# A change to a kernel

A Trainium2 kernel in raw Bass. Each change is traced through the code before it is run; then its result is given, and at the end why.

## The inputs

From the reference program:

~~~python
D_MODEL = 2048
BATCH = 1
SEQ = 256
DEPTH = 1
GRID_W = 64
CTX_LEN = 256
RWKV_HEADS = 16
RWKV_HEAD_DIM = 64
RWKV_WIDTH = RWKV_HEADS * RWKV_HEAD_DIM
DECAY_LORA = 96
ICL_LORA = 96
GATE_LORA = 64
RWKV_GN_EPS = 64e-5
GLA_HEADS = 4
GLA_KEY_DIM = 128
GLA_VAL_DIM = 256
GLA_QK_WIDTH = GLA_HEADS * GLA_KEY_DIM
GLA_V_WIDTH = GLA_HEADS * GLA_VAL_DIM
GLA_GATE_LORA = 16
GLA_TAU = 16.0
GLA_CHUNK = 64
GLA_NORM_EPS = 1e-5
D_FF_RAW = -(-8 * D_MODEL // 3)
D_FF = -(-D_FF_RAW // 256) * 256
NORM_EPS = 1e-6
RWKV_SPLITS = (RWKV_WIDTH, RWKV_WIDTH, RWKV_WIDTH, DECAY_LORA, DECAY_LORA, ICL_LORA, ICL_LORA, GATE_LORA)
GLA_SPLITS = (GLA_QK_WIDTH, GLA_QK_WIDTH, GLA_V_WIDTH, GLA_V_WIDTH, GLA_GATE_LORA, GLA_GATE_LORA)
RWKV_IN = sum(RWKV_SPLITS)
MIX_IN = RWKV_IN + sum(GLA_SPLITS)
N_IN = MIX_IN + 2 * D_MODEL
kernel_name = 'hybrid_rwkv7_gla_gated_dit_block'
~~~

The reference program's inputs, by name, type and shape:

~~~text
x: float32 [1, 256, 2048]
c: float32 [1, 2048]
ctx: float32 [1, 256, 2048]
c_ctx: float32 [2048]
ada_w: float32 [1, 2048, 12288]
ada_b: float32 [1, 12288]
norm_pre_mix: float32 [1, 2048]
norm_post_mix: float32 [1, 2048]
norm_pre_ffn: float32 [1, 2048]
norm_post_ffn: float32 [1, 2048]
w_in: float32 [1, 2048, 10720]
shift_mu: float32 [1, 3520]
rwkv_w0: float32 [1, 2, 1024]
rwkv_w2: float32 [1, 2, 96, 1024]
rwkv_a0: float32 [1, 2, 1024]
rwkv_a2: float32 [1, 2, 96, 1024]
rwkv_g2: float32 [1, 64, 1024]
rwkv_k_k: float32 [1, 1024]
rwkv_k_a: float32 [1, 1024]
rwkv_r_k: float32 [1, 16, 64]
rwkv_ln_g: float32 [1, 1024]
rwkv_ln_b: float32 [1, 1024]
w_rwkv_up: float32 [1, 1024, 2048]
gla_alpha_up: float32 [1, 2, 16, 512]
gla_alpha_b: float32 [1, 2, 512]
gla_norm_g: float32 [1, 1024]
w_gla_up: float32 [1, 1024, 2048]
w_out: float32 [1, 2048, 2048]
ffn_w_gate: float32 [1, 2048, 5632]
ffn_w_up: float32 [1, 2048, 5632]
ffn_w_down: float32 [1, 5632, 2048]
~~~

## The kernel

This version passes the check below. Parts that the changes do not touch are left out, as marked.

~~~python
import math
from contextlib import ExitStack
import concourse.bass as bass
from concourse import mybir
D = 2048
SEQ = 256
CTX = 256
GRID_W = 64
GRID_H = SEQ // GRID_W
RH, RD = 16, 64
RW = RH * RD
LORA = 96
GLORA = 64
GH, GK, GV = 4, 128, 256
GQW, GVW = GH * GK, GH * GV
GLR = 16
FF = 5632
P = 128
# ... lines 19 to 22 left out
PAIRS = RW // P
C = 64
# ... lines 25 to 56 left out
KH = 8
# ... lines 58 to 63 left out
def hybrid_block(nc, A, out):
# ... lines 65 to 98 left out
    with top:
# ... lines 100 to 120 left out
        class Ring:
# ... lines 122 to 154 left out
            def split_hi(self, act, m, t, w=TILE, extra=0):
                s = m % self.R
                act.wait_ge(self.landed[s], landings(t, self.landed_before + 16 * extra))
                if not (isinstance(t, int) and t < self.S):
                    act.wait_ge(self.used, t - self.S + 1)
# ... lines 160 to 184 left out
        def bodies(eng, n, body, peel):
            first = 1 if peel else 0
# ... lines 187 to 226 left out
def phase_inputs(nc, A, env):
# ... lines 228 to 248 left out
        q, at = COL[name], 0
# ... lines 250 to 282 left out
    with ExitStack() as st:
        prow = alloc(st, "prow", [P, PROWS, P])
        xt = alloc(st, "xt", [P, 2, D])
# ... lines 286 to 306 left out
        with nc.Block() as block:
# ... lines 308 to 330 left out
            def _(sp):
                for n, (to, src) in enumerate(tokens):
                    sp.dma_start(to, src).then_inc(s_xt[n], 16)
# ... lines 334 to 393 left out
            def _(act):
                act.wait_ge(s_const, 1)
                for tile, row, n, w, src in pieces:
                    act.dma_start(prow[row:row + n, tile, 0:w], src).then_inc(s_prow, 16)
# ... lines 398 to 494 left out
def phase_w_in(nc, A, env):
# ... lines 496 to 506 left out
    with ExitStack() as st:
# ... lines 508 to 532 left out
        with nc.Block() as block:
            @block.sync
            def _(sp):
                def body(seg, i, before, prev):
                    for m in range(4):
                        src = w[:, KH * (m % 2):KH * (m % 2) + KH, bass.ds(i * 512 + (seg[0] + 256 * (m // 2)), 256)]
                        ring.load(sp, src, m, tile_no(i, 4, m + 4 * before), (KH, 256))
# ... lines 540 to 644 left out
            def _(pe):
                def body(seg, i, before, prev):
                    ts = slice(0, TOK)
                    for g in range(2):
                        if not start(i, before):
                            pe.wait_ge(s_evac, i * 2 + (2 * before + g - 1))
                        for q in range(2):
                            m = 2 * g + q
                            ring.wait_split(pe, m, tile_no(i, 4, m + 4 * before))
                            s = m % ring.S
# ... lines 655 to 667 left out
                for n, wide in enumerate(LORA_WIDE):
# ... lines 669 to 671 left out
                    for k in range(KT):
                        at = slice(k * wide, (k + 1) * wide)
                        last = mm3(pe, pp[n % 2][0:wide, 0:TOK], ring.hi[:, t % ring.S, at],
                                   ring.lo[:, t % ring.S, at], h_hi[:, k, :], h_lo[:, k, :], k == 0, k == KT - 1)
                    last.then_inc(ring.used, 1)
LATE_STEPS = {0: [(1, 0, 0, cg) for cg in range(2)],
# ... lines 678 to 681 left out
LATE_ORDER = [(k0 + per * i, cg + step * i) for n, seg in enumerate(W_IN_SEGMENTS) for i in range(seg[1] // 2)
              for per, k0, step, cg in LATE_STEPS[n]]
class LateModulation:
# ... lines 685 to 696 left out
    def steps(self, seg, i, lo, hi, back=0):
        key = W_IN_SEGMENTS.index(seg)
        c = len(LATE_STEPS[key])
        for j in range(lo, min(hi, c)):
            per, kk, step, cg = LATE_STEPS[key][j]
            t, kk = self.base[key] + j - c * back, kk - per * back
            if isinstance(i, int):
                yield 0, 0, i * c + t, i * per + kk, cg + step * i
# ... lines 705 to 725 left out
class Gates:
# ... lines 727 to 734 left out
    def begin(self, st, env, tag, first, tiles, banks):
        alloc, sem = env["alloc"], env["sem"]
        self.first, self.tiles, self.banks = first, tiles, banks
# ... lines 738 to 744 left out
    def load(self, eng, t):
        if t >= 2:
            eng.wait_ge(self.used, t - 1)
        at = MIX_IN + P * (self.first + t)
        eng.dma_start(self.raw[:, t % 2].rearrange("p (k n) -> p k n", k=KT), self.w[:, :, at:at + P])\
           .then_inc(self.landed[t % 2], 16)
    def multiply(self, pe, at, count):
        for m in range(at, at + count):
            t, k = m // KT, m % KT
            nb = len(self.banks)
            if k == 0:
                if t >= nb:
                    pe.wait_ge(self.copied, t - nb + 1)
                pe.wait_ge(self.landed[t % 2], 16 * ((self.first + t) // 2 + 1))
# ... lines 759 to 762 left out
    def copy(self, act, t):
# ... lines 764 to 767 left out
        act.activation(self.stage[:, s], self.banks[t % len(self.banks)][:, 0:SEQ], ACT.Copy).then_inc(self.copied, 1)
    def store(self, eng, t):
        eng.wait_ge(self.copied, t + 1)
        eng.dma_start(self.px[T_GATE + self.first + t, :, CTX:], self.stage[:, t % self.STAGES])\
# ... lines 772 to 775 left out
def phase_rwkv_pre(nc, A, out, env):
# ... lines 777 to 802 left out
    with ExitStack() as st:
# ... lines 804 to 833 left out
        lead, per = 32, (KT * gates.tiles - 32) // PAIRS
        def finished(j):
            return [t for t in range(gates.tiles) if lead + per * j < KT * (t + 1) <= lead + per * (j + 1)]
        with nc.Block() as block:
# ... lines 838 to 921 left out
            def _(act):
                act.wait_ge(s_lx, 80)
                for n in range(5):
                    act.activation(lmid[:, n], lpad[:, n, :, 1:SEQ + 1], ACT.Copy,
# ... lines 926 to 931 left out
                def middle(j):
# ... lines 933 to 936 left out
                    for n, m in enumerate((PAIRS + j, 2 * PAIRS + j)):
                        act.activation(mid[:, b, n], pad[:, b, n, :, 1:SEQ + 1], ACT.Copy,
                                       scale=one_minus_mu[:, m:m + 1])
                    act.activation(rmid[:, b, :], rpad[:, b, 1:SEQ + 1], ACT.Copy, scale=one_minus_mu[:, j:j + 1])\
                       .then_inc(s_mk, 1)
                def gate(j):
# ... lines 943 to 945 left out
                    act.activation(post[:, j % 2, 1, :], pgate, ACT.Copy).then_inc(s_post, 1)
# ... lines 947 to 1058 left out
def phase_rwkv_scan(nc, A, out, env, y_sum, yb, raw):
    alloc, psum, sem = (env[k] for k in ("alloc", "psum", "sem"))
    shared_d, r_d, dir_d, yb_d = (env[k] for k in ("shared_d", "r_d", "dir_d", "yb_d"))
    U8 = PAIRS
    GROW = 5
    names = {}
    def sm(name, d):
        if (name, d) not in names:
            names[name, d] = sem(f"s_{name}_{'fb'[d]}")
        return names[name, d]
    with ExitStack() as st:
        masks = alloc(st, "masks", [P, 2, 3 + GROW, C])
        half_eye = alloc(st, "half_eye", [P, U8, C])
        g = alloc(st, "b_gla", [P, U8, SEQ])
        eye = env["ident"]
        def pair_of(name, shape, dt=f32):
            return [alloc(st, f"{name}_{x}", [P] + shape, dt) for x in "fb"]
        kkv = pair_of("kkv", [2, U8, C])
        rc = pair_of("rc", [U8, C])
        ldr = pair_of("ldr", [3, U8, C])
        b = pair_of("b", [U8, C])
        e2 = pair_of("e2", [U8, C + 1])
        es = pair_of("es", [U8, C])
        q12 = pair_of("q12", [U8, 2, C])
        first = pair_of("first", [U8, C])
        grown = pair_of("grown", [U8, C])
        turned = pair_of("turned", [U8, C])
        step = pair_of("step", [U8, C])
        cross = pair_of("cross", [U8, C])
        xt = pair_of("xt", [U8, C])
        t2r2 = pair_of("t2r2", [U8, 2, C])
        t2, r2 = [[t[:, :, n, :] for t in t2r2] for n in range(2)]
        r1 = pair_of("r1", [U8, C])
        rhs = pair_of("rhs", [U8, C])
        vt = pair_of("vt", [U8, C])
        s1t = pair_of("s1t", [U8, C])
        s2t = pair_of("s2t", [U8, C])
        u = pair_of("u", [U8, C])
        S = pair_of("S", [U8, C])
        e_end = pair_of("e_end", [U8])
        keep = alloc(st, "keep", [P, U8 * C])
        refs = alloc(st, "refs", [P, 2])
        pa = [psum(st, f"pa{d}", 2 * U8 * C) for d in range(2)]
        pb = [psum(st, f"pb{d}", 2 * U8 * C) for d in range(2)]
        BANK = 512
        gates = env["gates"].begin(st, env, "s", 2 * KT - Gates.SCAN, Gates.SCAN,
                                   [pb[1][:, n * BANK:(n + 1) * BANK] for n in range(2)])
        STRICT, INCL, LOWER, LEVEL = range(4)
        HEAD = [slice(0, C), slice(C, P)]
        def flat(t):
# ... lines 1109 to 1114 stand in the diff
            return over_units(masks[:, d, n, :])
        def narrow(p, part=0):
            at = part * (BANK // 2)
            return p[:].rearrange("p (b x) -> p b x", b=2)[:, :, at:at + BANK // 2].rearrange("p b (u c) -> p b u c", c=C)
        def paired(p):
            return p[:].rearrange("p (u q c) -> p u q c", q=2, c=C)
# ... lines 1121 to 1132 stand in the diff
        HALVES = [(c, d) for c in range(NCH) for d in range(2)]
        def latent(c):
            return c >= CTX // C
        def first_latent(c):
            return c == CTX // C
        def adds(c):
            return c >= NCH - 2
        def at_token(c, d):
            return (c - 4) * C if d == 0 else (LAST - c) * C
        def run(step):
            def go(name, at, *which):
                if at and name in step:
                    step[name](*at, *which)
            go("prepare", HALVES[0])
            for n in range(len(HALVES) + 2):
                d = n % 2
                now = HALVES[n] if n < len(HALVES) else None
                last = HALVES[n - 2] if n >= 2 else None
                lev = HALVES[n - 1] if 1 <= n <= len(HALVES) else None
                ahead = HALVES[n + 1] if n + 1 < len(HALVES) else None
                early = now and latent(now[0]) and last
                go("grow", lev, 0)
                go("stage", lev, 1)
                go("rhs", last)
                go("prepare1", now)
                go("grow", lev, 1)
                go("stage", lev, 2)
                go("u", last)
                go("prepare2", now)
                go("grow", lev, 2)
                go("stage", lev, 3)
                if early:
                    go("prepare", ahead)
                go("output", last)
                go("prepare3", now)
                go("state", last)
                go("ends", now)
                go("grow", lev, 3)
                go("stage", lev, 4)
                go("scores1", now)
                go("scores2", now)
                go("grow", lev, 4)
                go("close", lev)
                go("open", now)
                go("tokens", now)
                go("flips", now)
                if not early:
                    go("prepare", ahead)
                go("inverse", lev)
        with nc.Block() as block:
            @block.sync
            def _(sp):
                for c, d in HALVES:
                    at = c * C if d == 0 else (LAST + 4 - c if latent(c) else LAST - 4 - c) * C
                    if c:
                        for n in ("q1", "b", "s2tr"):
                            sp.wait_ge(sm(n, d), c)
                    sp.dma_start(ldr[d][:].rearrange("p a u t -> p (a u) t"), dir_d[d, :, :, at:at + C])\
                      .then_inc(sm("in", d), 16)
# ... lines 1192 to 1200 left out
                    if latent(c):
# ... lines 1202 to 1207 left out
            def _(dve):
                dve.memset(keep[:], 1.0).then_inc(sm("init", 0), 1)
                dve.wait_ge(sm("init", 0), 1)
                dve.memset(keep[:].rearrange("p (u c) -> p u c", u=U8)[:, :, 0:1], 0.0).then_inc(sm("init", 0), 1)
                for n, v in ((0, REF), (1, -REF)):
                    dve.memset(refs[:, n:n + 1], v).then_inc(sm("init", 0), 1)
                for h in range(2):
                    own = eye[HEAD[h], HEAD[h]]
                    dve.tensor_scalar(half_eye[HEAD[h]], own.unsqueeze(1).broadcast_to([C, U8, C]), 0.5, None, ALU.mult).then_inc(sm("init", 0), 1)
                    for t in cross + first:
                        dve.tensor_copy(t[HEAD[h]], own.unsqueeze(1).broadcast_to([C, U8, C])).then_inc(sm("init", 0), 1)
# ... lines 1219 to 1223 left out
                def prepare(c, d):
# ... lines 1225 to 1228 left out
                    dve.tensor_tensor_scan(out=flat(b[d])[:, rev], data0=keep[:],
                                           data1=ldr[d][:, 0].rearrange("p u c -> p (u c)")[:, rev], initial=0.0,
                                           op0=ALU.mult, op1=ALU.add).then_inc(sm("b", d), 1)
                def prepare1(c, d):
                    dve.wait_ge(sm("es", d), c + 1)
                    dve.tensor_tensor(ldr[d][:, 1:3], ldr[d][:, 1:3], es[d][:].unsqueeze(1).broadcast_to([P, 2, U8, C]),
                                      ALU.mult).then_inc(sm("s12", d), 1)
                def prepare2(c, d):
# ... lines 1237 to 1240 left out
                    dve.tensor_tensor(q12[d][:, :, 0, :], kkv[d][:, 0], decays(d, 1), ALU.mult).then_inc(sm("q1", d), 1)
                def prepare3(c, d):
                    if not latent(c):
# ... lines 1244 to 1247 left out
                    dve.tensor_tensor(q12[d][:, :, 1, :], rc[d][:], decays(d, 0), ALU.mult).then_inc(sm("q2", d), 1)
                def turn(c, d, l, src):
                    dve.transpose(turned[d][:], src).then_inc(sm("turned", d), 1)
                    dve.wait_ge(sm("turned", d), c * GROW + (l + 1))
                    dve.tensor_tensor(quads(step[d][:]), quads(turned[d][:]), mask(LEVEL + l, d), ALU.mult)\
                       .then_inc(sm("step", d), 1)
                def stage(c, d, l):
                    dve.wait_ge(sm("step", d), c * GROW + l)
                    dve.wait_ge(sm("level", d), c * GROW + l)
                    turn(c, d, l, narrow(level(d, l - 1)))
                def scores1(c, d):
                    if c:
                        dve.wait_ge(sm("level", d), c * GROW)
# ... lines 1261 to 1263 left out
                    dve.copy_predicated(quads(first[d][:]), mask(LOWER, d).bitcast(mybir.dt.uint32), narrow(pb[d]))\
                       .then_inc(sm("first", d), 1)
                def scores2(c, d):
                    n = 2 if latent(c) else 1
                    dve.wait_ge(sm("t2r2", d), c + 1)
                    dve.tensor_tensor(t2r2[d][:, :, 0:n, :], paired(pa[d])[:, :, 0:n, :],
                                      masks[:, d, STRICT:STRICT + n, :].unsqueeze(1).broadcast_to([P, U8, n, C]), ALU.mult)\
                       .then_inc(sm("t2", d), 1)
                    if latent(c):
                        dve.wait_ge(sm("r1s", d), c - 3)
                        dve.tensor_tensor(quads(r1[d][:]), narrow(pb[d]), mask(INCL, d), ALU.mult)\
                           .then_inc(sm("r1", d), 1)
                def close(c, d):
                    low, high = (32, 0) if d else (0, 32)
                    dve.wait_ge(sm("grown", d), c * GROW + GROW)
                    if c:
                        dve.wait_ge(sm("k", d), c)
                    for h in range(2):
                        dve.transpose(cross[d][64 * h + low:64 * h + low + 32, :, high:high + 32],
                                      grown[d][64 * h + high:64 * h + high + 32, :, low:low + 32])\
                           .then_inc(sm("cross", d), 1)
                def open_(c, d):
                    dve.wait_ge(sm("first", d), c + 1)
                    if c:
                        dve.wait_ge(sm("step", d), c * GROW)
                    turn(c, d, 0, first[d][:])
                def inverse(c, d):
                    dve.wait_ge(sm("k", d), c + 1)
                    dve.scalar_tensor_tensor(out=quads(xt[d][:]), in0=narrow(pa[d]), scalar=0.5,
                                             in1=quads(half_eye[:]), op0=ALU.mult, op1=ALU.add)\
                       .then_inc(sm("inverse", d), 1)
                def state(c, d):
# ... lines 1296 to 1302 stand in the diff
                       .then_inc(sm("S", d), 1)
                def output(c, d):
                    if not adds(c):
                        return
# ... lines 1307 to 1313 stand in the diff
            def _(act):
                act.wait_ge(sm("init", 0), 16)
                def prepare(c, d):
                    act.wait_ge(sm("b", d), c + 1)
                    if c:
                        act.wait_ge(sm("s12", d), c)
                    act.activation(es[d][:], b[d][:], ACT.Exp, bias=refs[:, 1:2], scale=-1.0).then_inc(sm("es", d), 1)
                    if c:
                        act.wait_ge(sm("q1", d), c)
                    if latent(c) and not first_latent(c):
                        act.wait_ge(sm("q2", d), c - 4)
                    act.activation(decays(d, 0), b[d][:], ACT.Exp, bias=refs[:, 0:1]).then_inc(sm("e2", d), 1)
                def ends(c, d):
                    last = 0 if d else C - 1
                    if c:
                        act.wait_ge(sm("S", d), c)
                    act.activation(e_end[d][:].unsqueeze(2), b[d][:, :, last:last + 1], ACT.Exp).then_inc(sm("e_end", d), 1)
                    if (c, d) == (0, 0):
                        gates.copy(act, 0)
                def output(c, d):
                    if not latent(c) or adds(c):
# ... lines 1335 to 1341 stand in the diff
                def flips(c, d):
                    act.wait_ge(sm("s1tr", d), c + 1)
                    act.activation(quads(s1t[d][:]), narrow(pa[d]), ACT.Copy).then_inc(sm("s1t", d), 1)
                    act.wait_ge(sm("s2tr", d), c + 1)
                    act.activation(quads(s2t[d][:]), narrow(pb[d]), ACT.Copy).then_inc(sm("s2t", d), 1)
                def stage(c, d, l):
                    act.wait_ge(sm("turned", d), c * GROW + (l + 1))
                    act.activation(quads(grown[d][:]), narrow(level(d, l - 1)), ACT.Copy).then_inc(sm("grown", d), 1)
                    if (c, d, l) == (0, 0, 4):
                        gates.copy(act, 1)
                def close(c, d):
                    act.wait_ge(sm("level", d), c * GROW + GROW)
                    act.activation(quads(grown[d][:]), narrow(level(d, GROW - 1)), ACT.Copy).then_inc(sm("grown", d), 1)
                def rhs_copy(c, d):
                    act.wait_ge(sm("rhs", d), c + 1)
                    act.activation(quads(rhs[d][:]), narrow(pb[d]), ACT.Copy).then_inc(sm("rhsc", d), 1)
                def u_step(c, d):
                    act.wait_ge(sm("u", d), c + 1)
                    act.activation(quads(u[d][:]), narrow(pa[d]), ACT.Copy).then_inc(sm("uc", d), 1)
                run(dict(prepare=prepare, ends=ends, output=output,
                         tokens=tokens, flips=flips, stage=stage, close=close, rhs=rhs_copy, u=u_step))
            @block.gpsimd
            def _(pool):
                for t in S:
                    pool.memset(t[:], 0.0).then_inc(sm("cleared", 0), 1)
                pool.wait_ge(sm("gla_in", 0), 16)
                pool.tensor_copy(yb[:, 0], g[:]).then_inc(sm("gla_hi", 0), 1)
                pool.wait_ge(sm("gla_hi", 0), 1)
                pool.tensor_tensor(yb[:, 1], g[:], b32(yb[:, 0]), ALU.subtract).then_inc(sm("gla_lo", 0), 1)
                pool.wait_ge(sm("gla_lo", 0), 1)
            @block.tensor
            def _(pe):
# ... lines 1374 to 1382 stand in the diff
                    pe.wait_ge(sm("q1", d), c + 1)
                    pe.wait_ge(sm("s12", d), c + 1)
                    if c:
                        pe.wait_ge(sm("rhsc", d), c)
                    if latent(c) and not first_latent(c):
                        if adds(c - 1):
                            pe.wait_ge(sm("ysum", d), 1)
# ... lines 1390 to 1396 stand in the diff
                    n = 2 if latent(c) else 1
                    if c:
                        pe.wait_ge(sm("sadd", d), c)
# ... lines 1400 to 1417 stand in the diff
                    pe.wait_ge(sm("first", d), c + 1)
                    if latent(c):
                        pe.wait_ge(sm("r1", d), c - 3)
                    turn_all(pb, kkv[d][:, 1], d).then_inc(sm("vtr", d), 1)
                def flips(c, d):
                    pe.wait_ge(sm("t2", d), c + 1)
                    turn_all(pa, ldr[d][:, 1], d).then_inc(sm("s1tr", d), 1)
                    pe.wait_ge(sm("vt", d), c + 1)
                    turn_all(pb, ldr[d][:, 2], d).then_inc(sm("s2tr", d), 1)
                def grow(c, d, l):
                    if (c, d) == (0, 0) and l < 4:
                        gates.multiply(pe, KT + 4 * l, 4)
                    pe.wait_ge(sm("step", d), c * GROW + (l + 1))
                    if l:
                        pe.wait_ge(sm("grown", d), c * GROW + l)
                    if l == 0:
# ... lines 1434 to 1449 stand in the diff
                    pe.wait_ge(sm("t2", d), c + 1)
# ... lines 1451 to 1468 stand in the diff
                        return
# ... lines 1470 to 1483 stand in the diff
                        return
# ... lines 1485 to 1496 stand in the diff
GLA_COPY = {4: 6, 8: 8, 13: 10}
def phase_gla(nc, A, out, env):
    alloc, psum, sem, col, px = (env[k] for k in ("alloc", "psum", "sem", "col", "px"))
    ident, ones, yb_d = (env[k] for k in ("ident", "ones", "yb_d"))
    BT = SEQ // P
    LEVELS = 8
    VT = GVW // P
    ORDER = [(l, d) for l in range(LEVELS) for d in range(2)]
    (s_w, s_lx, s_q, s_k, s_v, s_g, s_zero, s_z, s_zc, s_abs, s_exp, s_ln, s_la, s_b, s_qp, s_kp, s_vp, s_vt, s_vtc,
     s_be, s_bx, s_kc, s_kt, s_ktc, s_S, s_Sc, s_qb, s_qbm, s_diff, s_e, s_Q, s_K, s_att, s_sel, s_sel2, s_o, s_oc,
# ... lines 1507 to 1519 left out
    with ExitStack() as st:
# ... lines 1521 to 1530 left out
        vt = alloc(st, "g_vt", [P, 2 * BT, GVW])
# ... lines 1532 to 1537 left out
        S = [alloc(st, f"g_S{d}", [P, GH, GV]) for d in range(2)]
# ... lines 1539 to 1544 left out
        one = alloc(st, "one", [P, 1])
# ... lines 1546 to 1552 left out
        with nc.Block() as block:
# ... lines 1554 to 1594 left out
            def _(act):
# ... lines 1596 to 1616 left out
                for f in range(GH):
                    act.activation(q[:, f].rearrange("p (c r) -> p c r", r=GRID_H),
                                   qr[:, f].rearrange("p (r c) -> p c r", c=GRID_W), ACT.Copy, scale=float(GK) ** -0.5)
                    act.activation(q_twice[:, f].rearrange("p (c r) -> p c r", r=GRID_H),
                                   qr[:, f].rearrange("p (r c) -> p c r", c=GRID_W), ACT.Copy,
                                   scale=2 * float(GK) ** -0.5).then_inc(s_qp, 1)
                for n in range(2 * VT * BT // 4):
                    act.wait_ge(s_vt, n + 1)
                    blk, f = n // 2, 4 * (n % 2)
                    act.activation(vt[:, blk, f * P:(f + 4) * P], pl[n % 4][:], ACT.Copy).then_inc(s_vtc, 1)
                for d in range(2):
# ... lines 1628 to 1630 left out
                    for n in range(2):
                        act.wait_ge(s_kt, 2 * d + n + 1)
                        act.activation(kct[:, 2 * n:2 * n + 2].rearrange("p f b s -> p (f b s)"), pl[n][:], ACT.Copy)\
                           .then_inc(s_ktc, 1)
                    for n in range(2):
                        act.wait_ge(s_S, 2 * d + n + 1)
                        act.activation(S[d][:, 2 * n:2 * n + 2, :].rearrange("p f v -> p (f v)"), pl[2 + n][:], ACT.Copy)\
# ... lines 1638 to 1640 left out
                for n, (l, d) in enumerate(ORDER):
# ... lines 1642 to 1646 left out
                    if l == LEVELS - 1:
                        act.wait_ge(s_att, n + 1)
                        src, dst = (0, 1) if d == 0 else (1, 0)
                        act.activation(att[:, :, src, dst, :], pl[2 * (n % 2)][:].rearrange("p (h t) -> p h t", h=GH),
                                       ACT.Copy).then_inc(s_sel2, 1)
                gates.copy(act, 12)
                gates.copy(act, 13)
                for n in range(VT // 2):
                    act.wait_ge(s_o, n + 1)
                    act.activation(o[:, 2 * n:2 * n + 2, :], po[n][:].rearrange("p (f t) -> p f t", f=2), ACT.Copy)\
# ... lines 1657 to 1666 left out
            def _(dve):
                step = [0]
                def done(ins):
                    step[0] += 1
                    ins.then_inc(s_v2, 1)
                    dve.wait_ge(s_v2, step[0])
# ... lines 1673 to 1708 left out
                def diff(n):
# ... lines 1710 to 1714 left out
                    x = B[d][:, :, CTX:].rearrange("p h (n two m) -> p h n two m", two=2, m=m)
                    e = E[:, n % 2].rearrange("p h (n two m) -> p h n two m", two=2, m=m)
# ... lines 1717 to 1761 left out
            def _(pe):
# ... lines 1763 to 1777 left out
                for n in range(2 * VT * BT // 4):
# ... lines 1779 to 1786 left out
                    for f in range(4):
                        src = vr[:, f0 + f, blk * P:(blk + 1) * P] if blk < BT else vp[:, f0 + f, (blk - BT) * P:(blk - BT + 1) * P]
                        last = pe.transpose(pl[n % 4][:, f * P:(f + 1) * P], src, ident[:])
                    last.then_inc(s_vt, 1)
                pe.wait_ge(s_vtc, 2 * VT * BT // 4)
                for d in range(2):
# ... lines 1793 to 1804 left out
                    for n in range(2):
                        for i in range(2):
                            h = 2 * n + i
                            for b in range(BT):
                                last = pe.matmul(pl[2 + n][:, i * GV:(i + 1) * GV], kct[:, h, b, :],
                                                 vt[:, b, h * GV:(h + 1) * GV], start=b == 0, stop=b == BT - 1)
# ... lines 1811 to 1813 left out
                def level(n, kk, qq, cross):
                    if n >= 2:
                        pe.wait_ge(s_sel, 2 * min(n - 1, 2 * (LEVELS - 1)))
                    if n >= 2 * (LEVELS - 1) + 2:
                        pe.wait_ge(s_sel2, 1)
                    blocks = ([(0, 1), (1, 0)][cross[1]],) if cross else ((0, 0), (1, 1))
                    for i, (sb, tb) in enumerate(blocks):
                        for h in range(GH):
                            last = pe.matmul(pl[2 * (n % 2) + i][:, h * P:(h + 1) * P], kk[:, h, sb * P:(sb + 1) * P],
                                             qq[:, h, tb * P:(tb + 1) * P], start=True, stop=True)
                    last.then_inc(s_att, 1)
                for n, (l, d) in enumerate(ORDER):
                    pe.wait_ge(s_Q, n + 1)
                    pe.wait_ge(s_K, n + 1)
                    level(n, K[:, n % 2], Q[:, n % 2], (True, d) if l == LEVELS - 1 else None)
                    gates.multiply(pe, 112 + 7 * n, 7)
                pe.wait_ge(s_qp, GH)
                level(len(ORDER), k[:], q_twice[:], None)
# ... lines 1832 to 1835 left out
                for f in range(VT):
                    h, at = f // 2, slice(f * P, (f + 1) * P)
                    dst = po[f // 2][:, (f % 2) * SEQ:(f % 2 + 1) * SEQ]
                    for b in range(BT):
                        pe.matmul(dst, vt[:, BT + b, at], att[:, h, b].rearrange("p b t -> p (b t)"),
                                  start=b == 0, stop=False)
                    for d in range(2):
                        last = pe.matmul(dst, S[d][:, h, (f % 2) * P:(f % 2 + 1) * P], qb[d][:, h, :],
# ... lines 1844 to 1855 left out
def two_banks(p, part):
    return p[:].rearrange("p (f a t) -> p f a t", f=2, a=2)[:, :, part]
# ... lines 1858 to 1866 left out
def phase_mix(nc, A, out, env, y, ya, yb, m, h2, hid, slots, raw, place):
# ... lines 1868 to 1901 left out
    row = place("o_gain_row", 64, [P, D])
# ... lines 1903 to 1928 left out
    with ExitStack() as st:
# ... lines 1930 to 1943 left out
        def two(t, n):
            return t[:, 2 * n:2 * n + 2, :].rearrange("p f t -> p (f t)")
        with nc.Block() as block:
# ... lines 1947 to 1995 left out
            def _(act):
                def low_half(t):
# ... lines 1998 to 2000 left out
                    act.activation(low[:], two_banks(pp[t % 2], 1), ACT.Copy).then_inc(s_low, 1)
# ... lines 2002 to 2009 left out
                def ya_hi(c):
                    act.wait_ge(s_y, c + 1)
                    act.activation(two(ya[:, 0], c), two(y, c), ACT.Copy).then_inc(s_yahi, 1)
                def m_hi(n):
                    act.wait_ge(s_m, n + 1)
                    act.activation(m[:, 0, 2 * n:2 * n + 2, :], work[:, n % 2], ACT.Copy).then_inc(s_hi, 1)
                ring.split_hi(act, 0, 0)
                ring.split_hi(act, 1, 1)
                for c in range(CH):
                    act.wait_ge(s_cen, c + 1)
                    act.activation(two(sq, c), two(y, c), ACT.Square).then_inc(s_sq, 1)
# ... lines 2021 to 2078 left out
                for p in range(KT // 2):
                    act.wait_ge(s_hb, 2 * p + 2)
                    act.activation(h2[:, 0, 2 * p:2 * p + 2, :], hb[:, p % 2], ACT.Copy).then_inc(s_hhi, 1)
# ... lines 2082 to 2086 left out
                def hid_hi(n, at):
                    act.wait_ge(s_fb, n + 1)
                    act.activation(hid[:, 0, bass.ds(at, 2), :], stage[:], ACT.Copy).then_inc(s_fhi, 1)
                def body(i):
                    for g in range(2):
                        first = isinstance(i, int) and i == 0 and g == 0
                        for n in range(4 * g, 4 * g + 4):
                            if not (first and n < 2):
                                fring.split_hi(act, n, tile_no(i, 8, n))
                            if n % 4 == 1 and not first:
                                gate_sigmoid(i * 2 + (g - 1))
                            if n % 4 == 2 and not first:
# ... lines 2099 to 2118 left out
            def _(pool):
                def add_post(c):
                    pool.wait_ge(s_aff, 2 * c + 2)
                    pool.tensor_tensor(two(y, c), two(y, c), two(post, c), ALU.add).then_inc(s_b, 1)
                    pool.wait_ge(s_b, c + 1)
                    pool.tensor_tensor(two(y, c), two(y, c), two(post, CH + c), ALU.mult).then_inc(s_y, 1)
# ... lines 2125 to 2128 left out
            def _(dve):
# ... lines 2130 to 2157 left out
                def normed(c):
                    dve.wait_ge(s_spread, c + 1)
                    dve.tensor_tensor(two(y, c), pm[c][:], two(y, c), ALU.mult).then_inc(s_gn, 1)
# ... lines 2161 to 2273 left out
                def body(i):
                    for g in range(2):
                        first = isinstance(i, int) and i == 0 and g == 0
# ... lines 2277 to 2312 left out
            def _(pe):
# ... lines 2314 to 2324 left out
                for n in range(CH):
                    pe.matmul(pm[n][:], head_ones[:], two(y, n), start=True, stop=True).then_inc(s_mean, 1)
# ... lines 2327 to 2454 left out
        def place(name, kb, shape, dt=f32):
            return nc.alloc_sbuf_tensor_at(name, shape, dt, offset=base + int(1024 * kb))
# ... lines 2457 to 2519 left out
~~~

## The check

Each version is built for the chip and then run in the instruction-level simulator with its race detector on. The run must end, and the outputs must be finite and agree with the reference within bounds. A version can fail by a data race, a semaphore race, a deadlock, NaN or inf, wrong values, a read of memory that it has not written, or a refusal by the build. The simulator fills memory that was never written with NaN and refuses most reads of bytes that still belong to an earlier tile.

## Change 1, to the kernel above

~~~diff
--- before.py
+++ after.py
@@ -1109,6 +1109,8 @@
             return t[:].rearrange("p u c -> p (u c)")
         def quads(t):
             return t.rearrange("p (b u) c -> p b u c", b=2)
+        def by_parity(t):
+            return t.rearrange("p (u b) c -> p b u c", b=2)
         def over_units(t):
             return t.unsqueeze(1).unsqueeze(1).broadcast_to([P, 2, U8 // 2, C])
         def mask(n, d):
@@ -1121,12 +1123,17 @@
         def decays(d, before):
             at = 1 - before if d == 0 else before
             return e2[d][:, :, at:at + C]
-        def place(p, j, h, part=0):
-            at = (j // 4) * BANK + part * (BANK // 2) + (j % 4) * C
+        def by_feature(p, j, h, part=0):
+            at = (j % 2) * BANK + part * (BANK // 2) + (j // 2) * C
             return p[HEAD[h], at:at + C]
-        def place_pair(p, j, h, n):
-            at = (j // 4) * BANK + (j % 4) * 2 * C
-            return p[HEAD[h], at:at + n * C]
+        def by_token(p, j, h, part=0):
+            at = h * BANK + part * (BANK // 2) + (j // 2) * C
+            return p[HEAD[j % 2], at:at + C]
+        def by_token_pair(p, j, h, n):
+            at = h * BANK + (j // 2) * 2 * C
+            return p[HEAD[j % 2], at:at + n * C]
+        def placed(l):
+            return by_token if l % 2 else by_feature
         def level(d, l):
             return (pb if l % 2 else pa)[d]
         LAST = NCH - 1
@@ -1296,7 +1303,7 @@
                     if c == LAST:
                         return
                     dve.wait_ge(sm("st", d), c + 1)
-                    dve.tensor_tensor(quads(S[d][:]), quads(S[d][:]), narrow(pa[d], 1), ALU.add).then_inc(sm("sadd", d), 1)
+                    dve.tensor_tensor(by_parity(S[d][:]), by_parity(S[d][:]), narrow(pa[d], 1), ALU.add).then_inc(sm("sadd", d), 1)
                     dve.wait_ge(sm("sadd", d), c + 1)
                     dve.wait_ge(sm("e_end", d), c + 1)
                     dve.tensor_tensor(S[d][:], S[d][:], e_end[d][:].unsqueeze(2).broadcast_to([P, U8, C]), ALU.mult)\
@@ -1307,7 +1314,7 @@
                     yat = y_sum[:, :, at_token(c, d):at_token(c, d) + C]
                     dve.wait_ge(sm("y", d), c - 3)
                     dve.wait_ge(sm("ycopy", 1 - d), 2)
-                    dve.tensor_tensor(quads(yat), quads(yat), narrow(pb[d]), ALU.add).then_inc(sm("ysum", d), 1)
+                    dve.tensor_tensor(by_parity(yat), by_parity(yat), narrow(pb[d]), ALU.add).then_inc(sm("ysum", d), 1)
                 run(dict(prepare=prepare, prepare1=prepare1, prepare2=prepare2, prepare3=prepare3, stage=stage, scores1=scores1, scores2=scores2,
                          close=close, open=open_, inverse=inverse, state=state, output=output))
             @block.scalar
@@ -1335,7 +1342,7 @@
                         return
                     act.wait_ge(sm("y", d), c - 3)
                     yat = y_sum[:, :, at_token(c, d):at_token(c, d) + C]
-                    act.activation(quads(yat), narrow(pb[d]), ACT.Copy).then_inc(sm("ycopy", d), 1)
+                    act.activation(by_parity(yat), narrow(pb[d]), ACT.Copy).then_inc(sm("ycopy", d), 1)
                 def tokens(c, d):
                     act.wait_ge(sm("vtr", d), c + 1)
                     act.activation(quads(vt[d][:]), narrow(pb[d]), ACT.Copy).then_inc(sm("vt", d), 1)
@@ -1374,9 +1381,18 @@
                 gates.multiply(pe, 0, KT)
                 pe.wait_ge(sm("init", 0), 16)
                 pe.wait_ge(sm("cleared", 0), 2)
-                UNITS = [(j, h) for i in range(U8) for j, h in ((i, 0), ((i + U8 // 2) % U8, 1))]
-                def of(t, j, h):
+                FOURS = [[(j, 0), (j + 1, 1), (j, 1), (j + 1, 0)] for j in range(0, U8, 2)]
+                UNITS = [unit for four in FOURS for unit in four]
+                def feat(t, j, h):
                     return t[HEAD[h], j, :]
+                def tok(t, j, h):
+                    return t[HEAD[j % 2], U8 // 2 * h + j // 2, :]
+                def flip(t, j, h):
+                    return t[HEAD[j % 2], j // 2 * 2 + h, :]
+                def odd_last(t, j, h):
+                    return t[HEAD[h], U8 // 2 * (j % 2) + j // 2, :]
+                def held(l):
+                    return tok if l % 2 else odd_last
                 def scores1(c, d):
                     if (c, d) == (0, 1):
                         pe.wait_ge(gates.copied, Gates.SCAN)
@@ -1390,7 +1406,7 @@
                         else:
                             pe.wait_ge(sm("ycopy", d), c - 4)
                     for j, h in UNITS:
-                        last = pe.matmul(place(pb[d], j, h), of(q12[d][:, :, 0, :], j, h), of(ldr[d][:, 1], j, h),
+                        last = pe.matmul(by_token(pb[d], j, h), feat(q12[d][:, :, 0, :], j, h), feat(ldr[d][:, 1], j, h),
                                          start=True, stop=True)
                     last.then_inc(sm("n", d), 1)
                 def scores2(c, d):
@@ -1400,18 +1416,19 @@
                     if latent(c):
                         pe.wait_ge(sm("q2", d), c - 3)
                     for j, h in UNITS:
-                        last = pe.matmul(place_pair(pa[d], j, h, n), of(ldr[d][:, 2], j, h),
+                        last = pe.matmul(by_token_pair(pa[d], j, h, n), feat(ldr[d][:, 2], j, h),
                                          q12[d][HEAD[h], j, 0:n, :].rearrange("p q c -> p (q c)"), start=True, stop=True)
                     last.then_inc(sm("t2r2", d), 1)
                     if latent(c):
                         pe.wait_ge(sm("first", d), c + 1)
                         for j, h in UNITS:
-                            last = pe.matmul(place(pb[d], j, h), of(ldr[d][:, 1], j, h), of(q12[d][:, :, 1, :], j, h),
+                            last = pe.matmul(by_token(pb[d], j, h), feat(ldr[d][:, 1], j, h), feat(q12[d][:, :, 1, :], j, h),
                                              start=True, stop=True)
                         last.then_inc(sm("r1s", d), 1)
                 def turn_all(p, t, d):
-                    for j, h in UNITS:
-                        last = pe.matmul(place(p[d], j, h), of(t, j, h), eye[HEAD[h], HEAD[h]], start=True, stop=True)
+                    for j in range(0, U8, 2):
+                        at = (j // 4) * BANK + (j // 2 % 2) * P
+                        last = pe.transpose(p[d][:, at:at + P], t[:, j:j + 2, :].rearrange("p u c -> p (u c)"), eye[:])
                     return last
                 def tokens(c, d):
                     pe.wait_ge(sm("in_kkv", d), c * 16 + 16)
@@ -1434,16 +1451,17 @@
                         pe.wait_ge(sm("s1t", d), c + 1)
                     if l == 1:
                         pe.wait_ge(sm("s2t", d), c + 1)
-                    src = grown if l else first
+                    src, of = (grown, held(l - 1)) if l else (first, tok)
                     for j, h in UNITS:
-                        last = pe.matmul(place(level(d, l), j, h), of(step[d], j, h), of(src[d], j, h),
+                        last = pe.matmul(placed(l)(level(d, l), j, h), of(step[d], j, h), of(src[d], j, h),
                                          start=True, stop=True)
                     last.then_inc(sm("level", d), 1)
                 def inverse(c, d):
                     pe.wait_ge(sm("grown", d), c * GROW + GROW)
                     pe.wait_ge(sm("cross", d), c * 2 + 2)
+                    of = held(GROW - 1)
                     for j, h in UNITS:
-                        last = pe.matmul(place(pa[d], j, h), of(grown[d], j, h), of(cross[d], j, h),
+                        last = pe.matmul(placed(GROW)(pa[d], j, h), of(grown[d], j, h), of(cross[d], j, h),
                                          start=True, stop=True)
                     last.then_inc(sm("k", d), 1)
                 def rhs_sum(c, d):
@@ -1451,18 +1469,17 @@
                     pe.wait_ge(sm("vt", d), c + 1)
                     if c:
                         pe.wait_ge(sm("S", d), c)
-                    for n in range(0, len(UNITS), 2):
-                        two = UNITS[n:n + 2]
-                        for j, h in two:
-                            pe.matmul(place(pb[d], j, h), of(q12[d][:, :, 0, :], j, h), of(S[d], j, h), start=True, stop=False)
-                        for j, h in two:
-                            last = pe.matmul(place(pb[d], j, h), of(t2[d], j, h), of(vt[d], j, h), start=False, stop=True)
+                    for four in FOURS:
+                        for j, h in four:
+                            pe.matmul(by_token(pb[d], j, h), feat(q12[d][:, :, 0, :], j, h), feat(S[d], j, h), start=True, stop=False)
+                        for j, h in four:
+                            last = pe.matmul(by_token(pb[d], j, h), tok(t2[d], j, h), flip(vt[d], j, h), start=False, stop=True)
                     last.then_inc(sm("rhs", d), 1)
                 def u_step(c, d):
                     pe.wait_ge(sm("inverse", d), c + 1)
                     pe.wait_ge(sm("rhsc", d), c + 1)
                     for j, h in UNITS:
-                        last = pe.matmul(place(pa[d], j, h), of(xt[d], j, h), of(rhs[d], j, h), start=True, stop=True)
+                        last = pe.matmul(by_token(pa[d], j, h), tok(xt[d], j, h), tok(rhs[d], j, h), start=True, stop=True)
                     last.then_inc(sm("u", d), 1)
                 def output(c, d):
                     if not latent(c):
@@ -1470,14 +1487,13 @@
                     pe.wait_ge(sm("uc", d), c + 1)
                     pe.wait_ge(sm("r1", d), c - 3)
                     pe.wait_ge(sm("t2", d), c + 1)
-                    for n in range(0, len(UNITS), 2):
-                        two = UNITS[n:n + 2]
-                        for j, h in two:
-                            pe.matmul(place(pb[d], j, h), of(S[d], j, h), of(q12[d][:, :, 1, :], j, h), start=True, stop=False)
-                        for j, h in two:
-                            pe.matmul(place(pb[d], j, h), of(vt[d], j, h), of(r2[d], j, h), start=False, stop=False)
-                        for j, h in two:
-                            last = pe.matmul(place(pb[d], j, h), of(u[d], j, h), of(r1[d], j, h), start=False, stop=True)
+                    for four in FOURS:
+                        for j, h in four:
+                            pe.matmul(by_feature(pb[d], j, h), feat(S[d], j, h), feat(q12[d][:, :, 1, :], j, h), start=True, stop=False)
+                        for j, h in four:
+                            pe.matmul(by_feature(pb[d], j, h), flip(vt[d], j, h), tok(r2[d], j, h), start=False, stop=False)
+                        for j, h in four:
+                            last = pe.matmul(by_feature(pb[d], j, h), tok(u[d], j, h), tok(r1[d], j, h), start=False, stop=True)
                     last.then_inc(sm("y", d), 1)
                 def state(c, d):
                     if c == LAST:
@@ -1485,12 +1501,11 @@
                     pe.wait_ge(sm("uc", d), c + 1)
                     pe.wait_ge(sm("s1t", d), c + 1)
                     pe.wait_ge(sm("s2t", d), c + 1)
-                    for n in range(0, len(UNITS), 2):
-                        two = UNITS[n:n + 2]
-                        for j, h in two:
-                            pe.matmul(place(pa[d], j, h, 1), of(s2t[d], j, h), of(vt[d], j, h), start=True, stop=False)
-                        for j, h in two:
-                            last = pe.matmul(place(pa[d], j, h, 1), of(s1t[d], j, h), of(u[d], j, h), start=False, stop=True)
+                    for four in FOURS:
+                        for j, h in four:
+                            pe.matmul(by_feature(pa[d], j, h, 1), flip(s2t[d], j, h), flip(vt[d], j, h), start=True, stop=False)
+                        for j, h in four:
+                            last = pe.matmul(by_feature(pa[d], j, h, 1), flip(s1t[d], j, h), tok(u[d], j, h), start=False, stop=True)
                     last.then_inc(sm("st", d), 1)
                 run(dict(scores1=scores1, scores2=scores2, tokens=tokens, flips=flips,
                          grow=grow, inverse=inverse, rhs=rhs_sum, u=u_step, state=state, output=output))
~~~

### Trace

1. Hunks in order.
- `by_parity` is added: slot 2u+b seen as [b, u].
- `place` and `place_pair` become `by_feature`, `by_token`, `by_token_pair` and `placed`, on the two-bank tensors `pa[d]` and `pb[d]`.
- The DVE `state` and `output`, and the ScalarE `output`, view `S` and `y_sum` with `by_parity`.
- `UNITS` is reordered through `FOURS`. `of` splits into `feat`, `tok`, `flip`, `odd_last` and `held`.
- `scores1` and `scores2` write token layouts. `turn_all` becomes four 128-wide `pe.transpose`.
- `grow` and `inverse` alternate layouts. `rhs_sum`, `u_step`, `output` and `state` take new operands and groups of four.
- No wait or increment is added or removed.

2. Sizes and bounds. `pa[d]` holds 2\*8\*64 = 1024 fp32, two banks.
- `by_feature` for (7,1): bank 1, column 3\*64 = 192, ends at 256. With part=1 it ends at 512.
- `by_token` for (7,1): bank 1, slot 3, partitions 64-127.
- `by_token_pair` for (7,1), n=2: 512+384 to 1024.
- Over all (j,h), each placement covers the same columns and partitions as before, without overlap. For `by_token`, the triple (bank h, half j%2, slot j//2) is unique for each unit.

3. Do the score copies land where `tok` reads? `scores1` takes `feat` operands at HEAD[h] and writes bank h, slot j//2, half j%2. `quads(first[d][:])` with `narrow(pb[d])` maps bank b, slot u to tile slot 4b+u, that is 4h+j//2 in half j%2. That is exactly `tok`. For `scores2`, `paired(pa[d])` has u = 4h+j//2, so `t2` and `r2` are `tok` too. `r1` goes through `quads` from `by_token`, so it is also `tok`. These agree.

4. `turn_all`. For j=2, the input t[:, 2:4, :] is [128, 128] with columns (u c). The output row is u\*64+token, so the half is j%2. The output column is h\*64+feature, at = 0\*512+1\*128 = 128. Through `narrow`/`quads`, column 128+64h is slot 2+h. `flip(2,h)` reads HEAD[0], slot 2//2\*2+h = 2+h, and (3,h) reads HEAD[1], the same slot. For j=6, at = 512+128 = 640 and ends at 768, slot 4+2+h = 6+h; `flip(7,1)` gives slot 7. The block fits in part 0. Is the operand legal? `eye[HEAD[1], HEAD[1]]` and the GLA call `pe.transpose(..., ident[:])` show a 128-by-128 identity. An fp32 transpose writes its input dtype into fp32 PSUM, with K=128 and 128 columns. It is legal.

5. The grow chain.
- Open: `turn(c, d, 0, first[d][:])` gives `step` in `tok`. l=0 uses `tok`, `tok` and writes pa `by_feature`.
- Stage 1: `narrow(level(d, 0))` through `quads` gives slot 4(j%2)+j//2 in half h, which is `odd_last`. Both `step` and `grown` come from it; `held(0)` is `odd_last`. l=1 writes pb `by_token`.
- l=2: `held(1)` = `tok`, writes pa `by_feature`. l=3: `held(2)` = `odd_last`, writes pb `by_token`. l=4: `held(3)` = `tok`, writes pa `by_feature`.
- `close` copies level 4 into `grown`, so `odd_last`. DVE `close` builds `cross` from `grown` in the same slot and same 64-partition half. `held(4)` = `odd_last` fits both.
- `inverse` writes `placed(5)` = `by_token`, and `xt` becomes `tok`.
Both operands of every product start on the same partitions. The identities in `cross`, `first` and `half_eye` fill every slot of both halves. The filling of `masks` is left out. The mask is broadcast over slots, so only the two halves need equal patterns, which the old layout of one unit per half also used.

6. Solve and outputs. `rhs_sum` contracts `feat` q1 with `feat` S, then `tok` t2 with `flip` vt, giving tokens by value in `by_token`. The copy is `tok`, and `u_step` reads `tok(xt)`, `tok(rhs)`. `output` gives value by token: `feat` S, `flip` vt with `tok` r2, `tok` u with `tok` r1. It lands in bank j%2, slot j//2, half h. `by_parity(yat)` maps to slot 2(j//2)+j%2 = j. `state` writes `by_feature` part 1, and `by_parity(S[d][:])` restores slot j. Each `narrow` view read by DVE or ScalarE keeps a [P,2,4,64] shape.

7. Do open accumulation groups share a bank and quadrant? `start=True` clears a bank by quadrants. In `rhs_sum` the first four occupy (bank 0, low), (bank 1, high), (bank 1, low), (bank 0, high). In `output` and `state` they occupy (0, low), (1, high), (0, high), (1, low). All four are distinct, and each four closes before the next begins. The same holds for j=2 and j=6. No partial sum loses its bits.

8. Can different row tiles collide in a bank by quadrant? In scores, row h writes only bank h. In grow at even l and in `state`, row j%2 writes only bank j%2. Odd l and `inverse` again use row h with bank h. `u_step` has row j%2 with output half j%2, so one quadrant always sees one row tile.
 `rhs_sum` crosses. Unit (0,1): first product row 64, bank 1, low; second product row 0, bank 1, low. Between them stand (1,0) first, then (0,0) second on array tile (0,0), then (1,1) second. The later product uses array tile (0,0), so it follows (0,0) second through that tile. The tensor-engine page says matmuls start and end in program order, so the earlier row-64 product has ended. Unit (1,0): the second product uses tile (64,64), behind (1,1) second, which follows (1,0) first. This is also ordered.

9. `output`, same question. (0,1): row 64, bank 0, high, then row 0, bank 0, high; (1,1) second on tile (64,64) stands between and must follow (0,1) first on that tile. (1,0) is guarded likewise by (0,0) second. For the next four, unit (2,1) first on tile (64,64) follows (3,1) first there, after both (0,1) and (1,0) third. The argument repeats for j=4 and 6.
 Adjacent matmuls from different row tiles do meet one bank in different quadrants, for instance (1,1) second and (0,1) second in `rhs_sum`. The PSUM page's measured error is for the same bank and quadrant, while it quotes the vendor more broadly for row tiles. The old order also met this: (7,1) then (4,0), both in bank 1 from rows 64 and 0, and that version passes. A residual risk remains.

10. Off-diagonal array tiles, row 64 with output partition 0, are new. The Trainium skill's tensor page takes the row from the operand start and the column from the output start, at 0/32/64/96. They are legal.

11. Waits. Each PSUM region keeps its extent per phase, so the reader waits still cover it: `grow` l=0 on `s1t`, l=1 on `s2t`, `scores2` on `sadd`, `state` on `uc`, `scores1` on `rhsc` and `ysum`/`ycopy`. SBUF operands are still whole-tile guarded, for example `vtr` before the `vt` copy. Increments stay one per phase on the last matmul or transpose; `turn_all` returns its fourth transpose. Names: `of` is set locally in `grow` and `inverse`, and no printed line of the phase keeps `place`. Gate banks `pb[1]` remain fenced by `pe.wait_ge(gates.copied, Gates.SCAN)`.

12. Weighing. No layout, bit or wait fault was found. The riskiest new access is the accumulation whose two products come from different row tiles into one bank and quadrant, in `rhs_sum` and `output`. It is closed by the order in `FOURS = [[(j, 0), (j + 1, 1), (j, 1), (j + 1, 0)] ...]` with in-order matmul completion. A pass is expected; a PSUM conflict report is the main alternative.

Verdict before the run: it passes the check (chance of passing: 82 in 100).

### Result

The version failed with a data race.

~~~text
PsumBankConflict: PSUM bank conflict (core 0): PE WRITE(pb0) and the earlier PE WRITE(pb0) both use PSUM bank 5, partitions 0-31, and nothing orders them: the earlier instruction is PE instruction #3434 and engine PE is only synchronized with PE instructions through #3395. PSUM collision: two Tensor Engine matmuls from different row tiles (stationary operands at SBUF partitions 64 and 0, tiling mode 64x64) write the same PSUM bank quadrant (partitions 0-63 and 0-63) without ordering. The PE array runs different row tiles of one tiling mode concurrently; on trn2 this is NRT error 1004 (PSUM_COLLISION) at 4 or more fp32 columns per matmul and silently wrong sums at 1-2 columns.
Prior Instruction I-7702 :  PE Matmult out=[dt.float32@pb0_set+512:[[1024, 64], [1, 64]]] in=[dt.float32@S_f_set+32768:[[512, 64], [1, 64]], dt.float32@q12_f_set+65536:[[1024, 64], [1, 64]]] start_tensor_calc=True stop_tensor_calc=False tile_size=(64, 64) tile_position=(64, 0) 
Current Instruction I-7706 :  PE Matmult out=[dt.float32@pb0_set+512:[[1024, 64], [1, 64]]] in=[dt.float32@vt_f_set+64:[[512, 64], [1, 64]], dt.float32@t2r2_f_set+512:[[1024, 64], [1, 64]]] start_tensor_calc=False stop_tensor_calc=True tile_size=(64, 64) tile_position=(0, 0) 
  Fil
~~~

## Trying a fix

The message names two `rhs_sum` writes of unit (0,1), both to bank 1 of `pb[0]`, low half: #3434 reads `S_f` from row 64, and the current one reads slot 1 of `vt_f` from row 0. PE is synchronized only through #3395. The new `by_token` placement makes the `feat` and `tok` products of one unit use different row tiles whenever h differs from j%2. Steps 8 and 9 relied on the order in `FOURS`, which supplies no completion wait; the next four's first products cross back too. `output` has the same slip on `pb[d]`; `state` keeps row j%2 throughout. The repair must wait for completion at the row change. Running all first products before one wait removes the crossings back, but then only j < 2 may clear bits.

~~~diff
--- before.py
+++ after.py
@@ -1384,4 +1384,9 @@
                 FOURS = [[(j, 0), (j + 1, 1), (j, 1), (j + 1, 0)] for j in range(0, U8, 2)]
                 UNITS = [unit for four in FOURS for unit in four]
+                row_turns = [0]
+                def turn_rows(ins):
+                    row_turns[0] += 1
+                    ins.then_inc(sm("row_turn", 0), 1)
+                    pe.wait_ge(sm("row_turn", 0), row_turns[0])
                 def feat(t, j, h):
                     return t[HEAD[h], j, :]
@@ -1470,9 +1475,9 @@
                     if c:
                         pe.wait_ge(sm("S", d), c)
-                    for four in FOURS:
-                        for j, h in four:
-                            pe.matmul(by_token(pb[d], j, h), feat(q12[d][:, :, 0, :], j, h), feat(S[d], j, h), start=True, stop=False)
-                        for j, h in four:
-                            last = pe.matmul(by_token(pb[d], j, h), tok(t2[d], j, h), flip(vt[d], j, h), start=False, stop=True)
+                    for j, h in UNITS:
+                        last = pe.matmul(by_token(pb[d], j, h), feat(q12[d][:, :, 0, :], j, h), feat(S[d], j, h), start=j < 2, stop=False)
+                    turn_rows(last)
+                    for j, h in UNITS:
+                        last = pe.matmul(by_token(pb[d], j, h), tok(t2[d], j, h), flip(vt[d], j, h), start=False, stop=True)
                     last.then_inc(sm("rhs", d), 1)
                 def u_step(c, d):
@@ -1488,11 +1493,11 @@
                     pe.wait_ge(sm("r1", d), c - 3)
                     pe.wait_ge(sm("t2", d), c + 1)
-                    for four in FOURS:
-                        for j, h in four:
-                            pe.matmul(by_feature(pb[d], j, h), feat(S[d], j, h), feat(q12[d][:, :, 1, :], j, h), start=True, stop=False)
-                        for j, h in four:
-                            pe.matmul(by_feature(pb[d], j, h), flip(vt[d], j, h), tok(r2[d], j, h), start=False, stop=False)
-                        for j, h in four:
-                            last = pe.matmul(by_feature(pb[d], j, h), tok(u[d], j, h), tok(r1[d], j, h), start=False, stop=True)
+                    for j, h in UNITS:
+                        last = pe.matmul(by_feature(pb[d], j, h), feat(S[d], j, h), feat(q12[d][:, :, 1, :], j, h), start=j < 2, stop=False)
+                    turn_rows(last)
+                    for j, h in UNITS:
+                        pe.matmul(by_feature(pb[d], j, h), flip(vt[d], j, h), tok(r2[d], j, h), start=False, stop=False)
+                    for j, h in UNITS:
+                        last = pe.matmul(by_feature(pb[d], j, h), tok(u[d], j, h), tok(r1[d], j, h), start=False, stop=True)
                     last.then_inc(sm("y", d), 1)
                 def state(c, d):
~~~

On each side of `turn_rows`, every bank and half has one row tile, and the wait orders the two sides. The four units with j < 2 clear each bank and half once; later first products overwrite on clear bits, and the remaining products add. The counter rises once per wait, on PE alone, so it cannot lag or deadlock. One semaphore is added, and the total in use is not printed. That budget and a hidden layout fault are the remaining risks; a pass is likely. Chance of passing: 84 in 100.

The patched version stopped with an error in the simulator.

~~~text
RuntimeError: I-7721: start=False matmul into pb0 outside an open accumulation group in that PSUM bank (none started, already stopped, or the data belongs to another group): missing start=True?
~~~

### A second try, on top of the first

The first fault no longer shows at that point; the first patch fell short. The simulator tracks an open group, not only written bits. Counting from `I-7700` for the first product of (0,0), an inferred start, the 16 first products and one wait put second products at 7717 onward. Then `I-7721` is the second product of (2,0). It writes bank 0, low half, where (0,0) has just issued `stop=True`, so its group is already stopped. The patch had merged four units per bank and half into one start but left a stop on every unit. The repair must give each unit its own start and stop again, with none overlapping in a bank and half. Restored groups of four do that, and `turn_rows` must then stand after the first products and between fours, in `rhs_sum` and `output` alike.

~~~diff
--- before.py
+++ after.py
@@ -1475,9 +1475,12 @@
                     if c:
                         pe.wait_ge(sm("S", d), c)
-                    for j, h in UNITS:
-                        last = pe.matmul(by_token(pb[d], j, h), feat(q12[d][:, :, 0, :], j, h), feat(S[d], j, h), start=j < 2, stop=False)
-                    turn_rows(last)
-                    for j, h in UNITS:
-                        last = pe.matmul(by_token(pb[d], j, h), tok(t2[d], j, h), flip(vt[d], j, h), start=False, stop=True)
+                    for four in FOURS:
+                        if four is not FOURS[0]:
+                            turn_rows(last)
+                        for j, h in four:
+                            last = pe.matmul(by_token(pb[d], j, h), feat(q12[d][:, :, 0, :], j, h), feat(S[d], j, h), start=True, stop=False)
+                        turn_rows(last)
+                        for j, h in four:
+                            last = pe.matmul(by_token(pb[d], j, h), tok(t2[d], j, h), flip(vt[d], j, h), start=False, stop=True)
                     last.then_inc(sm("rhs", d), 1)
                 def u_step(c, d):
@@ -1493,11 +1496,14 @@
                     pe.wait_ge(sm("r1", d), c - 3)
                     pe.wait_ge(sm("t2", d), c + 1)
-                    for j, h in UNITS:
-                        last = pe.matmul(by_feature(pb[d], j, h), feat(S[d], j, h), feat(q12[d][:, :, 1, :], j, h), start=j < 2, stop=False)
-                    turn_rows(last)
-                    for j, h in UNITS:
-                        pe.matmul(by_feature(pb[d], j, h), flip(vt[d], j, h), tok(r2[d], j, h), start=False, stop=False)
-                    for j, h in UNITS:
-                        last = pe.matmul(by_feature(pb[d], j, h), tok(u[d], j, h), tok(r1[d], j, h), start=False, stop=True)
+                    for four in FOURS:
+                        if four is not FOURS[0]:
+                            turn_rows(last)
+                        for j, h in four:
+                            last = pe.matmul(by_feature(pb[d], j, h), feat(S[d], j, h), feat(q12[d][:, :, 1, :], j, h), start=True, stop=False)
+                        turn_rows(last)
+                        for j, h in four:
+                            pe.matmul(by_feature(pb[d], j, h), flip(vt[d], j, h), tok(r2[d], j, h), start=False, stop=False)
+                        for j, h in four:
+                            last = pe.matmul(by_feature(pb[d], j, h), tok(u[d], j, h), tok(r1[d], j, h), start=False, stop=True)
                     last.then_inc(sm("y", d), 1)
                 def state(c, d):
~~~

Each four opens four distinct bank and half regions and stops them before the next four starts. Every change between rows h and rows j%2 now has a completion wait, seven per phase call; with 16 calls of `rhs_sum` and 8 of `output` the counter reaches 168. The last product keeps only its `rhs` or `y` increment. What remains open is a wrong layout or a later conflict that neither run reached; the recount found none. Chance of passing: 88 in 100.

The patched version passed the check.

The run confirms the order between row tiles and the groups of four together, in the simulator only (the patched version was not run on a chip); neither hunk was tested alone. The patch cures the fault with a completion wait at each `turn_rows`. "The repair must give each unit its own start and stop" is too strong: `stop=True` only in the last four was untried. "168" rests on a left-out `NCH`, inferred as 8.

## Why change 1 failed

Two row tiles of one tiling mode that write one bank and quadrant need software ordering, by the message and by the Trainium skill's PSUM page. Before the change `of` and `place` both used `HEAD[h]`, so each quadrant saw one row tile.

The second fault has its own rule: for these products the simulator takes a `start=False` product only into a group still open in that bank half, and a neighbour's `stop=True` closes it.

The trace in hindsight. Step 8 reached the exact pair: "first product row 64, bank 1, low; second product row 0, bank 1, low". It then closed it with "so the earlier row-64 product has ended". That turned in-order completion into non-overlap. The tensor page also says that tiles run concurrently, with starts about 4 ns apart, so ordered ends do not keep two writes apart. A product standing between them on one array tile is no completion wait either. Comparing `HEAD[h]` in `feat` with `HEAD[j % 2]` in `tok`, and finding no `wait_ge` between the loops, would have decided it.

Step 9 repeats the error for `output`, which crosses at the same two units. Step 12 named this accumulation as the riskiest access, but wrongly called it closed by the order in `FOURS` and found no wait fault. Step 9's residual worry, different quadrants of one bank, still stands in the patched version and was not reported. Steps 3 to 7 hold on recount. Step 7's point that each four closes before the next begins is what the first try gave up and the patched version restored.

To carry over. When a relayout changes the operand start partitions or the output places of matmuls, list the row tile of each write per bank and quadrant, within one accumulation and from one to the next. Wherever it changes within one tiling mode, require that a wait or an explicit drain orders the two writes. In-order matmul completion does not replace that wait or drain. If the repair reorders the products, recheck where each group starts and stops.
